# A change to a kernel

A Trainium2 kernel in raw Bass. Each change is traced through the code before it is run; then its result is given, and at the end why.

## The inputs

From the reference program:

~~~python
D_MODEL = 2048
BATCH = 1
SEQ = 512
DEPTH = 1
CHUNK = 64
EPS = 1e-6
SSM_WIDTH = D_MODEL // 4
SSM_GROUP = 16
SSM_GROUPS = SSM_WIDTH // SSM_GROUP
SSM_STATE = 64
MLSTM_WIDTH = D_MODEL - SSM_WIDTH
MLSTM_HEADS = 4
MLSTM_HEAD_DIM = MLSTM_WIDTH // MLSTM_HEADS
CONV_WIDTH = 4
PEER_HEADS = 8
PEER_QUERY_DIM = 256
PEER_NKEYS = 128
PEER_TOPK = 16
PEER_EXPERTS = PEER_NKEYS * PEER_NKEYS
PEER_TOKEN_BLOCK = 128
IN_SPLITS = (SSM_WIDTH, MLSTM_WIDTH, MLSTM_WIDTH, MLSTM_HEADS, MLSTM_HEADS, D_MODEL, D_MODEL)
IN_WIDTH = sum(IN_SPLITS)
IN_OFFSETS = tuple(int(o) for o in np.cumsum(IN_SPLITS)[:-1])
kernel_name = 'hybrid_s5_mlstm_peer_block'
~~~

The reference program's inputs, by name, type and shape:

~~~text
x: float32 [1, 512, 2048]
norm1_g: float32 [1, 2048]
w_in: float32 [1, 2048, 7688]
lam_re: float32 [1, 32, 64]
lam_im: float32 [1, 32, 64]
log_dt: float32 [1, 32]
b_re: float32 [1, 32, 64, 16]
b_im: float32 [1, 32, 64, 16]
c_re: float32 [1, 32, 16, 64]
c_im: float32 [1, 32, 16, 64]
d_skip: float32 [1, 512]
w_glu: float32 [1, 512, 4096]
conv_w: float32 [1, 4, 1536]
conv_b: float32 [1, 1536]
w_q: float32 [1, 4, 384, 384]
w_k: float32 [1, 4, 384, 384]
w_v: float32 [1, 4, 384, 384]
b_i: float32 [1, 4]
b_f: float32 [1, 4]
mh_gain: float32 [1, 1536]
mlstm_skip: float32 [1, 1536]
w_mlstm_out: float32 [1, 1536, 2048]
w_out: float32 [1, 2048, 2048]
norm2_g: float32 [1, 2048]
w_query: float32 [1, 2048, 2048]
key1: float32 [1, 8, 128, 128]
key2: float32 [1, 8, 128, 128]
expert_u: float32 [1, 16384, 2048]
expert_v: float32 [1, 16384, 2048]
norm_f_g: float32 [2048]
~~~

## The kernel

This version passes the check below. Parts that the changes do not touch are left out, as marked.

~~~python
from contextlib import ExitStack
import numpy as np
import concourse.bass as bass
from concourse import mybir
ALU = mybir.AluOpType
ACT = mybir.ActivationFunctionType
AX_X = mybir.AxisListType.X
F32 = mybir.dt.float32
F32R = mybir.dt.float32r
I32 = mybir.dt.int32
U32 = mybir.dt.uint32
P = 128
T = 512
D = 2048
KC = D // P
SSM_W, ML_W, HEADS, HD = 512, 1536, 4, 384
SC, MC, HC = SSM_W // P, ML_W // P, HD // P
TB = T // P
STATE, GROUP, GROUPS = 64, 16, 32
PH, NKEY, TOPK = 8, 128, 16
# ... lines 21 to 24 left out
U_HEAD = 108
U_FILL = U_HEAD + 6 * PH
U_HOT = U_FILL + 4
GROUPS_E = 32
TD = T - P
BLOCKS = TD // 32
N_UP = 4 * GROUPS_E
N_FILL, N_HOT = 4 * PH, 4 * PH + 4
N_PLAIN = N_HOT + 4 * BLOCKS
U_PLAIN = U_HOT + 4 * BLOCKS
U_DOWN = U_FILL + N_UP - N_FILL
# ... lines 36 to 39 left out
SLOTS = PH * TOPK
BATCH = 9
O_GLU, O_QKV, O_YB, O_WO, O_UP = 60, 92, 132, 148, 164
V_G1, V_G2, V_GF, V_DSKIP, V_CW, V_CB, V_GAIN, V_SKIP = 0, 16, 32, 48, 52, 100, 112, 124
V_LRE, V_LIM, V_LDT, V_BI, V_BF, N_VEC = 136, 152, 168, 184, 185, 186
LOG2E, LN2_HI, LN2_LO = 1.4426950408889634, 0.693359375, -2.12194440e-4
# ... lines 46 to 52 stand in the diff
        base = (nc.sbuf_base + 63) // 64 * 64
        room = nc.sbuf_usable_end - base
        def S(name, shape, dt, kb):
            size = 4 * int(np.prod(shape[1:]))
            assert kb * 1024 + size <= room, (name, kb * 1024 + size, room)
            return nc.alloc_sbuf_tensor_at(name, shape, dt, offset=base + int(kb * 1024))
        def sem(name):
            return ctx.enter_context(nc.semaphore(name))
# ... lines 61 to 63 left out
        vec = S("vec", [P, N_VEC], F32, 202)
        ones = S("ones", [P, P], F32, 202.75)
        ones_r = S("ones_r", [P, P], F32R, 203.25)
        ident = S("ident", [P, P], F32, 203.75)
        tri = S("tri", [P, P], F32, 204.25)
        iota = S("iota", [P, P], F32, 204.75)
        rs = S("rs", [P, T], F32, 205.25)
# ... lines 71 to 73 left out
        xt = S("xt", [P, 2, T], F32, 184)
# ... lines 75 to 127 left out
        gcol = S("gcol", [P, TB], F32, 200)
# ... lines 129 to 134 left out
        h2 = S("h2", [P, KC, T], F32, 48)
        t_hi = S("t_hi", [P, KC, T], F32R, 96)
        t_lo = S("t_lo", [P, KC, T], F32R, 128)
        key_hi = S("key_hi", [P, PH, 2, NKEY], F32R, 160)
        key_lo = S("key_lo", [P, PH, 2, NKEY], F32R, 168)
        key_raw = S("key_raw", [P, PH, 2, NKEY], F32, 188)
# ... lines 141 to 143 left out
        v12 = S("v12", [P, 2, TB, TOPK], F32, 197)
        i12u = S("i12u", [P, 2, TB, TOPK], U32, 197.5)
        i12 = S("i12", [P, 2, TB, TOPK], F32, 198)
        cand = S("cand", [P, TB, TOPK, TOPK], F32, 88)
        eq = S("eq", [P, TB * TOPK, TOPK], F32, 92)
        tv = S("tv", [P, TB, TOPK], F32, 198.5)
# ... lines 150 to 155 stand in the diff
        sgl = S("sgl", [P, 2, T], F32, 192)
        slot_t = S("slot_t", [P, 2, T], F32, 82)
        gate_hi = S("gate_hi", [P, T], F32R, 80)
# ... lines 159 to 178 left out
        mm = [bank("mm0"), bank("mm1")]
        sb_ = [bank("sc0"), bank("sc1")]
        dn, st = bank("dn"), bank("st")
# ... lines 182 to 185 left out
        vo2 = [vo, [mm[0], mm[1], dn, st]]
# ... lines 187 to 197 left out
        proj_done, proj_free = sem("proj_done"), sem("proj_free")
# ... lines 199 to 202 left out
        xn_done, ahi_done = sem("xn_done"), sem("ahi_done")
        alo_done = [sem("alo_done0"), sem("alo_done1")]
# ... lines 205 to 233 left out
        up_out, up_in = [sem("up_out0"), sem("up_out1")], [sem("up_in0"), sem("up_in1")]
        h2_out, h2_in, g_in = sem("h2_out"), sem("h2_in"), sem("g_in")
        gated_done, acthi_done, actlo_done = sem("gated_done"), sem("acthi_done"), sem("actlo_done")
        v_done, v_free, half_done = sem("v_done"), sem("v_free"), sem("half_done")
# ... lines 238 to 243 stand in the diff
        dve_step, pool_step = sem("dve_step"), sem("pool_step")
        s5_step, ml_step, pk_step = sem("s5_step"), sem("ml_step"), sem("pk_step")
        waited = sem("waited")
# ... lines 247 to 249 left out
        def _(sp):
# ... lines 251 to 265 left out
            for g in range(GROUPS_D - 1):
                for v in range(8):
                    load_down(g, v)
                    if v == 0:
                        sp.wait_ge(proj_done, O_UP + N_UP)
# ... lines 271 to 274 left out
                    sp.wait_ge(up_out[v % 2], 64 * g + 16 * (v // 2) + 80)
# ... lines 276 to 283 left out
        def _(pool):
# ... lines 285 to 289 left out
            pool.dma_start(vec[:], a["vecs"]).then_inc(vec_in, 16)
# ... lines 291 to 302 left out
            with pool.Fori(0, KC // 2) as p:
                pool.wait_ge(ahi_done, 2 * p + 2)
                pool.tensor_tensor(hn_lo[:, 2 * p + 1, :], x[:, 2 * p + 1, :], hn_hi[:, 2 * p + 1, :].bitcast(F32),
                                   ALU.subtract).then_inc(alo_done[1], 1)
# ... lines 307 to 309 left out
            pool.wait_ge(proj_free, SC)
            with pool.Fori(0, SC) as c:
# ... lines 312 to 321 left out
                for k in range(4):
# ... lines 323 to 328 left out
                    pool.tensor_tensor(rin[:, 1, :], ptmp[:, 0, :], ptmp[:, 1, :], ALU.subtract).then_inc(prot_done, 1)
# ... lines 330 to 346 left out
            def conv_lo(h, c):
                pool.wait_ge(xchi_done, 3 * h + c + 1)
                pool.tensor_tensor(xc_lo[:, 3 * h + c, :], xcf[:, c % 2, :],
                                   xc_hi[:, 3 * h + c, :].bitcast(F32), ALU.subtract).then_inc(xclo_done, 1)
            for c in range(HC):
                conv_lo(0, c)
            def glu_block(p, b):
                pool.wait_ge(proj_free, O_GLU + 4 * p + 2 * b + 2)
# ... lines 355 to 439 left out
            with pool.Fori(0, KC // 2 - 1) as p:
                for b in range(2):
                    add_square(0, 2 * p + b, sq, b)
                    pool.wait_ge(proj_free, O_WO + 2 * p + b + 1)
# ... lines 444 to 446 left out
            def next_lo(m, k):
                nm, nk = (m, 1) if k == 0 else (m + 1, 0)
                pool.wait_ge(hi_done, 2 * nm + nk + 1)
                pool.tensor_tensor(wlo[:, nk, :], raw[:, nk, :], whi[:, nk, :].bitcast(F32), ALU.subtract)\
# ... lines 451 to 463 stand in the diff
                    for tb in range(TB):
                        e = eqs[r][:, tb * TOPK:(tb + 1) * TOPK, :]
                        last = pool.tensor_tensor(
                            e, e, i12[:, r, tb, :].unsqueeze(1).to_broadcast([P, TOPK, TOPK]), ALU.mult)
                    last.then_inc(eqm_done, 1)
            def head_lo(hd, units):
                for n in units:
                    next_lo(U_HEAD // 2 + 3 * hd + n // 2, n % 2)
            head_lo(0, range(1, 6))
            with pool.Fori(1, PH) as hd:
# ... lines 474 to 476 left out
            next_lo(U_FILL // 2, 0)
            indices(PH - 1)
            for jj in (1, 2, 3):
                next_lo((U_FILL + jj) // 2, jj % 2)
            pool.wait_ge(hot_used, 8 + 16 * BLOCKS)
            pool.dma_start(h2[:], h2_d).then_inc(h2_in, 16)
# ... lines 483 to 486 left out
            def load_up(n, k):
                pool.wait_ge(up_out[k], 16 * (n // 2) + 16)
# ... lines 489 to 493 left out
            pool.wait_ge(proj_done, O_UP + N_UP)
            pool.wait_ge(idx_done, 1)
            pool.wait_ge(ev_out, 16 * N_UP)
# ... lines 497 to 509 left out
            for k in range(2):
                pool.wait_ge(up_out[k], 16 * (N_UP // 2))
# ... lines 512 to 517 left out
            pool.wait_ge(gated_done, N_UP)
# ... lines 519 to 522 left out
        def _(act):
            def met():
                act.wait_ge(const_done, 4)
            def split_hi(m, k, free=None):
# ... lines 527 to 529 left out
                act.activation(whi[:, k, :], raw[:, k, :], ACT.Copy).then_inc(hi_done, 1)
            def next_hi(m, k, free):
                nm, nk = (m, 1) if k == 0 else (m + 1, 0)
                split_hi(nm, nk, free)
            def root(r):
                act.wait_ge(ms_done, r + 1)
                act.activation(rs[:], ms[:], ACT.Ln).then_inc(ln_done, 1)
                act.wait_ge(ln_done, r + 1)
                act.activation(rs[:], rs[:], ACT.Exp, scale=-0.5).then_inc(rt_done, 1)
            act.wait_ge(const_done, 4)
            act.activation(ones_r[:], ones[:], ACT.Copy).then_inc(onesr_done, 1)
# ... lines 541 to 548 left out
            with act.Fori(0, KC) as d:
                met()
                act.wait_ge(xn_done, d + 1)
                act.activation(hn_hi[:, d, :], x[:, d, :], ACT.Copy).then_inc(ahi_done, 1)
            for nu in range(SC):
                next_hi(nu // 2, nu % 2, (proj_done, nu))
                act.wait_ge(proj_done, nu + 1)
                act.activation(uT[:, nu, :], mm[nu % 2][:], ACT.Copy).then_inc(proj_free, 1)
            def spilled(m, k, func):
                next_hi(m, k, (proj_done, 2 * m + k))
                act.wait_ge(proj_done, 2 * m + k + 1)
                act.wait_ge(stage_out[k], 16 * (m - U_XM // 2))
                act.activation(stage[:, k, :], mm[k][:], func).then_inc(proj_free, 1)
                act.wait_ge(proj_free, 2 * m + k + 1)
# ... lines 563 to 567 left out
            act.activation(gt[0:HEADS, 2, :], gt[0:HEADS, 1, :], ACT.Exp, scale=-1.0).then_inc(ge_sem, 1)
# ... lines 569 to 572 left out
            act.activation(gout[0:HEADS, 2, :], gt[0:HEADS, 0, :], ACT.Exp, scale=-1.0).then_inc(gates_done, 1)
            for k in range(2):
                spilled(U_GA // 2 - 1, k, ACT.Sigmoid)
            with act.Fori(0, SC) as c:
                for k in range(4):
                    m = U_GA // 2 + 4 * c + k
                    spilled(m, 0, ACT.Sigmoid)
                    for r in range(2):
# ... lines 581 to 584 left out
                        act.activation(bus[:, r, :], sb_[r][:], ACT.Copy).then_inc(bus_done, 1)
                    spilled(m, 1, ACT.Sigmoid)
                act.wait_ge(yp_done, c + 1)
                act.activation(dtmp[:, 0, :], dtmp[:, 0, :], ACT.Gelu_apprx_tanh).then_inc(yg_done, 1)
                met()
                act.wait_ge(yg_done, c + 1)
                act.activation(y_hi[:, c, :], dtmp[:, 0, :], ACT.Copy).then_inc(yhi_done, 1)
            def conv_high(h, c):
# ... lines 593 to 598 left out
                act.activation(xc_hi[:, 3 * h + c, :], xcf[:, c % 2, :], ACT.Copy).then_inc(xchi_done, 1)
# ... lines 600 to 605 left out
            with act.Fori(0, 4) as q:
                for k in range(2):
                    for b in range(2):
                        act.wait_ge(proj_done, O_GLU + 8 * q + 4 * k + 2 * b + 2)
                        act.wait_ge(proj_free, O_GLU + 8 * q + 4 * k + 2 * b - 2)
                        act.activation(sgt[:, b, :], (mm, pv)[b][1][:], ACT.Sigmoid).then_inc(sg_done, 1)
                    split_hi(U_GLU // 2 + q + 1, k, (proj_done, O_GLU + 8 * q + 4 * k + 4))
            def xm_high(h):
                act.wait_ge(xm_in, 16 * h + 16)
                for c in range(HC):
                    act.activation(xm_hi[:, c, :], xmr[:, c, :], ACT.Copy).then_inc(xmhi_done, 1)
# ... lines 617 to 620 left out
            def tail_root(h):
                act.wait_ge(msd_done, h + 1)
                act.activation(rs[:], rd[:], ACT.Ln).then_inc(vln_done, 1)
                act.wait_ge(vln_done, h + 1)
                act.activation(rs[:], rs[:], ACT.Exp, scale=-0.5).then_inc(std_done, 1)
            def tail_high(h):
                for c in range(HC):
                    met()
                    act.wait_ge(hf_done, 3 * h + c + 1)
                    act.activation(xc_hi[:, 3 * h + c, :], hh[:, c, :], ACT.Copy).then_inc(hfhi_done, 1)
            def head(h, first, last):
                def qkv(j):
                    act.wait_ge(proj_done, O_QKV + 10 * h + j + 1)
                    src, scale = mm[j % 2][:], HD ** -0.5 if 3 <= j < 6 else 1.0
                    dst = q_hi[:, j, :] if j < 3 else k_hi[:, j - 3, :] if j < 6 else v_hi[:, j - 6, :]
                    act.activation(dst, src if j < 6 else src[:, 0:HD], ACT.Copy, scale=scale).then_inc(qkv_hi_done, 1)
# ... lines 637 to 639 left out
                def weighted_high(s):
                    act.wait_ge(pf_done, 4 * h + s + 1)
                    act.activation(p_hi[:, s, P * s:T], pf[:, s % 2, 0:T - P * s], ACT.Copy).then_inc(phi_done, 1)
# ... lines 643 to 671 left out
                split_hi(U_QKV // 2 + h + 1, 0, (proj_done, O_QKV + 10 * h + 10))
# ... lines 673 to 677 left out
                if not first:
                    tail_high(h - 1)
            act.wait_ge(proj_done, O_QKV)
# ... lines 681 to 688 left out
            def merged_high(p, k, split=True):
                if split:
                    next_hi(U_YB // 2 + p, k, (proj_done, O_YB + 2 * p + k))
                met()
                act.wait_ge(mt_done, 2 * p + k + 1)
                act.activation(mg_hi[:, 2 * p + k, :], mt[:, k, :], ACT.Copy).then_inc(mghi_done, 1)
# ... lines 695 to 701 left out
            act.activation(key_hi[:], key_raw[:], ACT.Copy).then_inc(khi_done, 1)
            with act.Fori(0, KC // 2) as p:
                for k in range(2):
                    next_hi(U_WO // 2 + p, k, (proj_done, O_WO + 2 * p + k))
# ... lines 706 to 728 stand in the diff
                for k in range(2):
                    if k or not first:
                        next_hi(m, k, (proj_done, O_UP + 4 * hd) if k == 0 else (qp_done, 2 * hd + 1))
                    act.wait_ge(qp_done, 2 * hd + k + 1)
                    act.wait_ge(sco_done, 2 * hd)
                    act.activation(qq_hi[:, k, :], pv[k][:], ACT.Copy).then_inc(qhi_done, 1)
            def ups(hd):
                m = U_HEAD // 2 + 3 * hd
                for jj in range(4):
                    next_hi(m + 1 + jj // 2, jj % 2,
                            (qp_done, 2 * hd + 2) if jj == 0 else (proj_done, O_UP + 4 * hd + jj))
                    stored_up(2 * hd + jj // 2, jj % 2)
                    gather_rows(hd, jj)
            def softmax_exp(hd):
                act.wait_ge(gsub_done, hd + 1)
                act.activation(ge[:], ge[:], ACT.Exp).then_inc(gexp_done, 1)
            queries(0, first=True)
            act.wait_ge(klo_done, 1)
            ups(0)
            with act.Fori(1, PH) as hd:
                queries(hd)
                softmax_exp(hd - 1)
# ... lines 751 to 760 stand in the diff
                        act.activation(gate_hi[:, 0:TD] if v == 0 else slot_t[:, v - 1, 0:TD],
                                       (dn, pv[0], pv[1])[v][:, 0:TD], ACT.Copy).then_inc(trc_done, 1)
            with act.Fori(0, BLOCKS // 2) as r2:
                for s2 in range(2):
                    block_no = 2 * r2 + s2
                    act.wait_ge(gst_out[s2], 16 * r2)
                    for s in range(4):
                        m, n = U_HOT // 2 + 2 * block_no + s // 2, 4 * block_no + s
                        next_hi(m, s % 2, (proj_done, O_UP + N_HOT + n))
                        for b in range(4):
                            act.wait_ge(hot_used, 8 + 4 * n + b + 1)
                            act.activation(gst[:, s2, :, 8 * s + 2 * b:8 * s + 2 * b + 2],
                                           bank_parts[b][:, :, 0, :].rearrange("p t j -> p j t"), ACT.Copy)\
                                .then_inc(gcopy_done, 1)
                        stored_up(N_HOT // 2 + 2 * block_no + s // 2, s % 2)
                        gather_rows(N_HOT // 4 + block_no, s)
                    act.wait_ge(gps_free, 4 + 16 * block_no + 16)
                    act.dma_start(g_d[block_no], gst[:, s2, :, :]).then_inc(gst_out[s2], 16)
            def act_high(par, v, n):
                act.wait_ge(gated_done, n + 1)
                act.activation(actb[:, par, 0, v, :], gl[:, v % 2, :], ACT.Copy).then_inc(acthi_done, 1)
            with act.Fori(0, (U_DOWN - 8 - U_PLAIN) // 4) as r:
                for s in range(4):
                    m, k = U_PLAIN // 2 + 2 * r + s // 2, s % 2
                    next_hi(m, k, (proj_done, O_UP + N_FILL - U_FILL + 2 * m + k))
                    stored_up(m - (U_FILL - N_FILL) // 2, k)
                    gather_rows(N_PLAIN // 4 + r, s)
            for v in range(8):
                m, k = U_DOWN // 2 - 4 + v // 2, v % 2
                next_hi(m, k, (proj_done, O_UP + N_FILL - U_FILL + 2 * m + k))
                stored_up(m - (U_FILL - N_FILL) // 2, k)
# ... lines 792 to 799 left out
            act.wait_ge(proj_done, O_UP + N_UP)
# ... lines 801 to 807 left out
            for v in range(8):
                if v < 7:
                    down_hi(GROUPS_D - 1, v)
                if v >= 6:
                    for d in range(8 * v - 48, 8 * v - 40):
# ... lines 813 to 815 left out
                        act.activation(sqf[:, d % 2, :], h2[:, d, :], ACT.Square).then_inc(sq_done, 1)
            root(2)
        @block.vector
        def _(dve):
# ... lines 820 to 826 left out
                def one(ins, wait=True, apart=False):
                    k[0] += 1
                    ins.then_inc(s, 1)
                    if wait:
                        dve.wait_ge(s, at + k[0])
                    if apart:
                        carrier()
                return one, k
            def carrier():
                dve.sem_inc(waited, 1)
# ... lines 837 to 840 left out
            def next_lo(m, k):
                nm, nk = (m, 1) if k == 0 else (m + 1, 0)
                split_lo(nm, nk)
# ... lines 844 to 854 left out
            def cols(v0, nv):
                return vec[:, v0:v0 + nv].rearrange("p (d o) -> p d o", o=1)
            dve.wait_ge(vec_in, 16)
            norm_scale(0)
            def xn(d):
                dve.scalar_tensor_tensor(x[:, d, :], x[:, d, :], cols(V_G1, KC)[:, d, :], rs[:],
                                         ALU.mult, ALU.mult).then_inc(xn_done, 1)
            def xlo(d):
                dve.wait_ge(ahi_done, d + 1)
                dve.tensor_tensor(hn_lo[:, d, :], x[:, d, :], hn_hi[:, d, :].bitcast(F32), ALU.subtract)\
                    .then_inc(alo_done[0], 1)
# ... lines 866 to 977 left out
            gi, g1, g2, gf = (gt[0:HEADS, i, :] for i in range(4))
# ... lines 979 to 1001 left out
            dve.tensor_tensor(gi, g1, g2, ALU.add).then_inc(ge_sem, 1)
            for k in range(2):
                next_lo(U_GA // 2 - 1, k)
            with dve.Fori(0, SC) as c:
                one, count = stepper(s5_step, S5_STEPS * c)
                dve.wait_ge(chunk_done, c + 1)
                for k in range(4):
# ... lines 1009 to 1014 left out
                    for lv in range(9):
# ... lines 1016 to 1019 left out
                        one(dve.scalar_tensor_tensor(tc_[:, w:2 * w], tc_[:, 0:w], pcos, dtmp[:, 0, 0:w],
                                                     ALU.mult, ALU.subtract), wait=False)
# ... lines 1022 to 1043 left out
                    dve.tensor_tensor(rout[:, 0, :], dtmp[:, 0, :], dtmp[:, 1, :], ALU.subtract).then_inc(out_r_done, 1)
                dve.wait_ge(out_r_done, 4 * c + 4)
                dve.wait_ge(cm_done, 4 * c + 4)
                dve.scalar_tensor_tensor(dtmp[:, 0, :], uc[:], rc[:, 4:5], dn[:], ALU.mult, ALU.add).then_inc(yp_done, 1)
# ... lines 1048 to 1067 left out
            with dve.Fori(0, 4) as q:
                for k in range(2):
                    for b in range(2):
# ... lines 1071 to 1073 left out
                        dve.tensor_tensor(vt[:, b, :], (mm, pv)[b][0][:], sgt[:, b, :], ALU.mult).then_inc(proj_free, 2)
# ... lines 1075 to 1080 left out
            def variance(h):
                dve.wait_ge(var_done, h + 1)
                dve.tensor_scalar(rd[:], dn[:], 1.0 / HD, EPS, ALU.mult, ALU.add).then_inc(msd_done, 1)
            def scale(one, h, last):
# ... lines 1085 to 1087 left out
            def finish(one, h):
# ... lines 1089 to 1095 left out
                for c in range(HC):
                    dve.wait_ge(hfhi_done, 3 * h + c + 1)
                    dve.tensor_tensor(xc_lo[:, 3 * h + c, :], hh[:, c, :], xc_hi[:, 3 * h + c, :].bitcast(F32),
                                      ALU.subtract).then_inc(hflo_done, 1)
            def head(one, h, first, last):
                def qkv(j):
# ... lines 1102 to 1111 left out
                    ins.then_inc(proj_free, 1)
# ... lines 1113 to 1122 left out
                def weighted_low(s):
                    dve.wait_ge(phi_done, 4 * h + s + 1)
                    dve.tensor_tensor(p_lo[:, s, P * s:T], pf[:, s % 2, 0:T - P * s],
                                      p_hi[:, s, P * s:T].bitcast(F32), ALU.subtract).then_inc(plo_done, 1)
# ... lines 1127 to 1179 left out
            with dve.Fori(1, HEADS - 1) as h:
                one, count = stepper(ml_step, steps0 + ML_STEPS * (h - 1))
                head(one, h, False, False)
                assert count[0] == ML_STEPS, count
            one, count = stepper(ml_step, steps0 + ML_STEPS * (HEADS - 2))
# ... lines 1185 to 1187 left out
            scale(one, HEADS - 1, True)
            finish(one, HEADS - 1)
            def merge(p, k, split=True):
                if split:
                    next_lo(U_YB // 2 + p, k)
                dve.wait_ge(yl_in[k], 32 * p + 32)
                dve.wait_ge(proj_done, O_YB + 2 * p + k + 1)
                dve.tensor_tensor(mt[:, k, :], mm[k][:], sbl[:, k, :], ALU.mult).then_inc(proj_free, 1)
                dve.wait_ge(proj_free, O_YB + 2 * p + k + 1)
                dve.tensor_tensor(mt[:, k, :], mt[:, k, :], yal[:, k, :], ALU.add).then_inc(mt_done, 1)
                dve.wait_ge(mghi_done, 2 * p + k + 1)
                dve.tensor_tensor(mg_lo[:, 2 * p + k, :], mt[:, k, :], mg_hi[:, 2 * p + k, :].bitcast(F32),
                                  ALU.subtract).then_inc(mglo_done, 1)
# ... lines 1201 to 1205 left out
            with dve.Fori(0, KC // 2) as p:
                for k in range(2):
                    next_lo(U_WO // 2 + p, k)
# ... lines 1209 to 1223 stand in the diff
                one(dve.max_index(io_[:, 0:8], vo_[:, 0:8], vals), wait=False)
                one(dve.match_replace(tw[:, 0:width], vo_[:, 0:8], vals, NEG_BIG), apart=True)
                one(dve.max(vo_[:, 8:16], tw[:, 0:width]), apart=True)
                one(dve.max_index(io_[:, 8:16], vo_[:, 8:16], tw[:, 0:width]), apart=True)
            def query_lo(hd):
                for k in range(2):
                    dve.wait_ge(qhi_done, 2 * hd + k + 1)
# ... lines 1231 to 1248 stand in the diff
                one(dve.tensor_copy(ab[:], ab_u[:]))
                for r in range(2):
                    dve.wait_ge(sco_free, 2 * hd + 2)
# ... lines 1252 to 1257 stand in the diff
                one(dve.reciprocal(gz[:, 1, :], gz[:, 0, :]))
                one(dve.tensor_tensor(slot[:, 0, :, hd, :], ge[:], gz[:, 1, :].unsqueeze(2)
                                      .to_broadcast([P, TB, TOPK]), ALU.mult), wait=False)
                for r in range(2):
                    dve.wait_ge(eqm_done, 2 * hd + r + 1)
                    dve.tensor_reduce(slot[:, 1 + r, :, hd, :], eqs[r].rearrange("p (b k) a -> p b k a", b=TB),
# ... lines 1264 to 1269 stand in the diff
                one, count = stepper(pk_step, PICK_STEPS + PK_STEPS * (hd - 1))
                query_lo(hd)
                gates(one, hd - 1)
# ... lines 1273 to 1279 stand in the diff
            dve.wait_ge(slot_done, 2 * PH)
            gate_g, i_g, j_g = (slot[:, v, TB - 1, :, :].rearrange("p h k -> p (h k)") for v in range(3))
            step(dve.tensor_tensor(idx_f[:, 0, :], iota[:], ident[:], ALU.mult))
# ... lines 1283 to 1285 left out
            dve.scalar_tensor_tensor(idx_e[:], idx_f[:, 0, :], float(T), tok[:].to_broadcast([P, SLOTS]),
                                     ALU.mult, ALU.add)
            step(dve.tensor_scalar(idx_f[:, 1, :], j_g, 1.5, 0.25, ALU.subtract, ALU.mult))
# ... lines 1289 to 1295 left out
            iota_b = iota[:].unsqueeze(1).to_broadcast([P, 8, P])
            dve.wait_ge(h2_out, 16)
            lo_cols = gate_lo[:].rearrange("p (n w) -> p n w", w=8)
            def hot_rows(n8, b):
                dve.wait_ge(hot_used, 4 * n8 + 4)
                dve.tensor_tensor(hot_j[:, b, :, :], iota_b, j_cols[:, n8, :].unsqueeze(2).to_broadcast([P, 8, P]),
                                  ALU.is_equal).then_inc(hotj_done, 1)
                dve.tensor_tensor(hot_i[:, b, :, :], iota_b, i_cols[:, n8, :].unsqueeze(2).to_broadcast([P, 8, P]),
                                  ALU.is_equal)
                dve.wait_ge(hotj_done, n8 + 1)
                dve.tensor_tensor(hot_jg[:, b, :, 0, :], hot_j[:, b, :, :],
                                  g_cols[:, n8, :].unsqueeze(2).to_broadcast([P, 8, P]), ALU.mult)
                dve.tensor_tensor(hot_jg[:, b, :, 1, :], hot_j[:, b, :, :],
                                  lo_cols[:, n8, :].unsqueeze(2).to_broadcast([P, 8, P]), ALU.mult)\
# ... lines 1310 to 1314 left out
                    dve.tensor_tensor(part, part, bank_parts[b][:, :, 1, :].rearrange("p t j -> p j t"), ALU.add)\
                        .then_inc(gps_free, 1)
            dve.sem_inc(gps_free, 4)
# ... lines 1318 to 1335 stand in the diff
                                  ALU.mult).then_inc(gated_done, 1)
            def act_low(par, v, n):
                dve.wait_ge(acthi_done, n + 1)
                dve.tensor_tensor(actb[:, par, 1, v, :], gl[:, v % 2, :], actb[:, par, 0, v, :].bitcast(F32),
                                  ALU.subtract).then_inc(actlo_done, 1)
            def down_lo(g, v):
                split_lo((U_DOWN + v + 1) // 2 + 4 * g, (v + 1) % 2)
            def add_down(g, q):
                for b in range(4):
                    dve.wait_ge(v_done, 16 * g + 4 * q + b + 1)
                    dve.tensor_tensor(h2[:, 4 * q + b, 0:TD], h2[:, 4 * q + b, 0:TD], vo2[q % 2][b][:, 0:TD],
                                      ALU.add).then_inc(v_free, 1)
            def weigh(s, b, fill, first=False):
                dve.wait_ge(gv_in[b], 16 * fill)
                if first:
# ... lines 1351 to 1372 left out
                    if slots:
                        for c in (range(2) if v == 0 else range(v + 1, v + 2)):
                            weigh(BATCH * (g - 1) + c, c % 3, 3 * (g - 1) + c // 3 + 1, peeled and c == 0)
# ... lines 1376 to 1384 stand in the diff
            dve.wait_ge(h2_in, 16)
            down_group(0, False)
            down_group(1, True, peeled=True)
            with dve.Fori(2, GROUPS_D - 1) as g:
                down_group(g, True)
            def add_gathered():
                for b in range(4):
                    dve.wait_ge(acct_done, b + 1)
                    dve.tensor_tensor(h2[:, 4 * b:4 * b + 4, TD:T], h2[:, 4 * b:4 * b + 4, TD:T],
# ... lines 1394 to 1409 left out
            for d in range(KC):
                dve.scalar_tensor_tensor(fin[:, d, :], h2[:, d, :], vec[:, V_GF + d:V_GF + d + 1], rs[:],
                                         ALU.mult, ALU.mult).then_inc(fin_done, 1)
        @block.tensor
        def _(pe):
# ... lines 1415 to 1420 left out
            def proj(m, k, o, rh, rl, kc=KC, b=None, c0=0, wait=True):
                if wait:
                    pe.wait_ge(lo_done, 2 * m + k + 1)
                pe.wait_ge(proj_free, o - 1)
# ... lines 1425 to 1427 left out
                last.then_inc(proj_done, 1)
            def sum_squares(r):
                pe.wait_ge(qsum_done, (KC + 1) * r)
                pe.matmul(st[:], ones[:], sq_sum[:], start=True, stop=True).then_inc(ssq_done, 1)
# ... lines 1432 to 1436 left out
            for d in range(KC):
                pe.wait_ge(alo_done[d % 2], d // 2 + 1)
                last = mm3(mm[0][:], *w(0, P * d), hn_hi[:, d, :], hn_lo[:, d, :], d == 0, d == KC - 1)
            last.then_inc(proj_done, 1)
# ... lines 1441 to 1443 left out
            last.then_inc(proj_done, 1)
# ... lines 1445 to 1476 left out
            pe.wait_ge(proj_free, O_GLU)
            with pe.Fori(0, 4) as q:
                for k in range(2):
                    pe.wait_ge(lo_done, U_GLU + 2 * q + k + 1)
                    for j in range(4):
                        pe.wait_ge(proj_free, O_GLU + 8 * q + 4 * k + 2 * (j // 2) - 2)
# ... lines 1483 to 1485 left out
                        last.then_inc(proj_done, 1)
# ... lines 1487 to 1497 left out
            def head(h, first):
                ma = U_QKV // 2 + h
                o = O_QKV + 10 * h
                def qk(j):
                    pe.wait_ge(proj_free, o + j - 1)
# ... lines 1503 to 1505 left out
                    last.then_inc(proj_done, 1)
                def value(s):
                    pe.wait_ge(proj_free, o + 6 + s - 1)
# ... lines 1509 to 1512 left out
                    last.then_inc(proj_done, 1)
# ... lines 1514 to 1535 left out
                pe.wait_ge(proj_free, o + 6)
# ... lines 1537 to 1549 left out
                pe.wait_ge(proj_free, o + 10)
                pe.wait_ge(pv_free, 3 * h)
                pe.wait_ge(hc_done, 3 * h)
                for c in range(HC):
                    cs = slice(P * c, P * c + P)
                    for s in range(TB):
                        last = mm3(heads_out[c][:, P * s:T], v_hi[:, s, cs], v_lo[:, s, cs],
                                   p_hi[:, s, P * s:T], p_lo[:, s, P * s:T], s == 0, s == TB - 1)
# ... lines 1558 to 1562 left out
            def merged(k, chunks):
                for d in chunks:
                    last = mm3(mm[k][:], *w(k, P * d), xc_hi[:, d, :], xc_lo[:, d, :], d == 0, d == MC - 1)
# ... lines 1566 to 1574 left out
            for k in range(2):
                merged(k, range(MC - HC, MC)).then_inc(proj_done, 1)
            with pe.Fori(1, KC // 2) as p:
                for k in range(2):
                    proj(U_YB // 2 + p, k, O_YB + 2 * p + k, xc_hi, xc_lo, MC)
            pe.wait_ge(mglo_done, KC)
# ... lines 1581 to 1597 stand in the diff
                    pe.wait_ge(qlo_done, 2 * hd + k + 1)
                    pe.wait_ge(sco_free, 2 * hd)
                    for tb in range(TB):
                        ts_ = slice(P * tb, P * tb + P)
                        last = mm3(sb_[k][:, ts_], qq_hi[:, k, ts_], qq_lo[:, k, ts_],
                                   key_hi[:, hd, k, :], key_lo[:, hd, k, :], True, True)
# ... lines 1604 to 1609 stand in the diff
                    pe.wait_ge(qlo_done, 2 * PH)
                    for v in range(3):
                        for tb in range(TB - 1):
                            last = pe.transpose((dn, pv[0], pv[1])[v][:, P * tb:P * tb + P],
                                                slot[:, v, tb, :, :].rearrange("p h k -> p (h k)"), ident[:])
                        last.then_inc(tr_done, 1)
                proj((U_FILL + jj) // 2, jj % 2, O_UP + N_FILL + jj, t_hi, t_lo)
            pe.sem_inc(hot_used, 8)
            with pe.Fori(0, BLOCKS) as r:
                for s in range(4):
                    m, k, n = U_HOT // 2 + 2 * r + s // 2, s % 2, 4 * r + s
                    pe.wait_ge(lo_done, 2 * m + k + 1)
                    pe.wait_ge(proj_free, O_UP + N_HOT + n - 1)
                    for d in range(KC):
                        last = mm3(mm[k][:], *w(k, P * d), t_hi[:, d, :], t_lo[:, d, :], d == 0, d == KC - 1)
# ... lines 1625 to 1633 left out
                    last.then_inc(proj_done, 1)
            with pe.Fori(U_PLAIN // 2, U_DOWN // 2) as m:
                for k in range(2):
                    proj(m, k, O_UP + N_FILL - U_FILL + 2 * m + k, t_hi, t_lo)
# ... lines 1638 to 1654 left out
            pe.sem_inc(v_free, 8)
            with pe.Fori(0, GROUPS_D - 1) as g:
                for v in range(8):
                    if v == 2:
                        pe.wait_ge(proj_free, O_UP + N_UP)
# ... lines 1660 to 1722 left out
def _s5_tables(i):
    b_tab = np.zeros((SC + 1, P, 2, P), np.float32)
    c_tab = np.zeros((P, 2, 16, 32), np.float32)
    for g in range(GROUPS):
        c, k, half = g // 8, g // 2 % 4, g % 2
# ... lines 1728 to 1755 left out
~~~

## The check

Each version is built for the chip and then run in the instruction-level simulator with its race detector on. The run must end, and the outputs must be finite and agree with the reference within bounds. A version can fail by a data race, a semaphore race, a deadlock, NaN or inf, wrong values, a read of memory that it has not written, or a refusal by the build. The simulator fills memory that was never written with NaN and refuses most reads of bytes that still belong to an earlier tile. The race detector takes semaphore waits and drains, with what follows from them, as order. Queue order serves between TensorE's matmuls and transposes, except in the row-tile case below; on another engine it does not order a compute instruction's write after an earlier compute instruction's read, whatever the distance. It also counts as data races, when nothing orders them, two engines on one PSUM bank and 32-partition quadrant, reads included; two matmuls from different row tiles of one tiling mode into one bank and quadrant; and two Pool instructions in which different Q7 cores both read or both write the same 16 partitions, the cores being counted from each operand's start partition. A wait on an engine's compute instruction covers its earlier compute instructions. Most reads of SBUF or PSUM bytes last written under another tensor's name are refused, padding included.

## Change 1, to the kernel above

~~~diff
--- before.py
+++ after.py
@@ -46,7 +46,7 @@
 ROUND = 12582912.0
 HALF_PI = (1.5703125, 4.837512969970703125e-4, 7.54978995489188216e-8)
 NEG_BIG = -3.0e38
-S5_STEPS, ML_STEPS, PK_STEPS, PICK_STEPS = 164, 23, 67, 64
+S5_STEPS, ML_STEPS, PK_STEPS, PICK_STEPS = 164, 23, 68, 65
 def build(nc, a, out_d):
     ctx = ExitStack()
     with ctx:
@@ -150,6 +150,7 @@
         pos = S("pos", [P, TB, TOPK], U32, 198.75)
         ab_u = S("ab_u", [P, 2, TB, TOPK], U32, 199)
         ab = S("ab", [P, 2, TB, TOPK], F32, 199.5)
+        rst = S("rst", [P, TB], F32, 200.5)
         ge = S("ge", [P, TB, TOPK], F32, 200)
         gz = S("gz", [P, 2, TB], F32, 200.25)
         slot = S("slot", [P, 3, TB, PH, TOPK], F32, 176)
@@ -238,6 +239,7 @@
         idx_done, el_in, ac_done, acc_done = sem("idx_done"), sem("el_in"), sem("ac_done"), sem("acc_done")
         gv_in = [sem(f"gv_in{i}") for i in range(3)]
         acct_done, acct_free = sem("acct_done"), sem("acct_free")
+        rs_ready, rst_done, gelu_done = sem("rs_ready"), sem("rst_done"), sem("gelu_done")
         gn_in, upn_in = sem("gn_in"), [sem("upn_in0"), sem("upn_in1")]
         ev_out = sem("ev_out")
         fin_done, fin_out = sem("fin_done"), sem("fin_out")
@@ -451,13 +453,10 @@
                     .then_inc(lo_done, 1)
             pool.wait_ge(proj_free, O_UP)
             pool.dma_start(h2_d, h2[:]).then_inc(h2_out, 16)
+            next_lo(U_HEAD // 2, 0)
             pool.wait_ge(khi_done, 1)
+            pool.wait_ge(alo_done[1], KC)
             pool.tensor_tensor(key_lo[:], key_raw[:], key_hi[:].bitcast(F32), ALU.subtract).then_inc(klo_done, 1)
-            next_lo(U_HEAD // 2, 0)
-            with pool.Fori(0, KC // 2) as p:
-                pool.wait_ge(ahi_done, KC + 2 * p + 2)
-                pool.tensor_tensor(t_lo[:, 2 * p + 1, :], xt[:, 1, :], t_hi[:, 2 * p + 1, :].bitcast(F32),
-                                   ALU.subtract).then_inc(alo_done[1], 1)
             def indices(hd):
                 for r in range(2):
                     pool.wait_ge(eq_done, 2 * hd + r + 1)
@@ -706,23 +705,23 @@
                     act.wait_ge(qsum_done, 2 * p + k)
                     act.wait_ge(proj_free, O_WO + 2 * p + k + 1)
                     act.activation(sq[:, k, :], h2[:, 2 * p + k, :], ACT.Square).then_inc(sq_done, 1)
+            g2 = vec[:, V_G2:V_G2 + KC]
+            act.wait_ge(proj_done, O_UP)
+            for d in range(KC):
+                act.wait_ge(proj_free, O_WO + d + 1)
+                act.activation(t_hi[:, d, :], h2[:, d, :], ACT.Copy, scale=g2[:, d:d + 1]).then_inc(ahi_done, 1)
+                if d == 7:
+                    next_hi(U_HEAD // 2, 0, (proj_done, O_UP))
             root(1)
-            next_hi(U_HEAD // 2, 0, (proj_done, O_UP))
-            with act.Fori(0, KC // 2) as p:
-                for k in range(2):
-                    met()
-                    act.wait_ge(xn_done, KC + 2 * p + k + 1)
-                    act.activation(t_hi[:, 2 * p + k, :], xt[:, k, :], ACT.Copy).then_inc(ahi_done, 1)
             ev_dst = ev_d.rearrange("(g i j) (q c) -> g q i j c", i=P, j=4, q=4)
             def gather_rows(g, q):
                 act.dma_start(ev_dst[g, q], a["stream"][U_DOWN + 4 * g + q].rearrange("i (j c) -> i j c", j=4))\
                     .then_inc(ev_out, 16)
             def stored_up(half, k):
                 n = 2 * half + k
-                act.wait_ge(proj_done, O_UP + n + 1)
-                act.wait_ge(up_out[k], 16 * half)
-                act.activation(sgl[:, k, :], mm[k][:], ACT.Gelu_apprx_tanh).then_inc(proj_free, 1)
                 act.wait_ge(proj_free, O_UP + n + 1)
+                act.activation(sgl[:, k, :], sgl[:, k, :], ACT.Gelu_apprx_tanh).then_inc(gelu_done, 1)
+                act.wait_ge(gelu_done, n + 1)
                 act.dma_start(up_d[n], sgl[:, k, :]).then_inc(up_out[k], 16)
             def queries(hd, first=False):
                 m = U_HEAD // 2 + 3 * hd
@@ -751,10 +750,10 @@
                 ups(hd)
             for jj in range(4):
                 next_hi((U_FILL + jj) // 2, jj % 2, (proj_done, O_UP + N_FILL + jj))
+                if jj == 1:
+                    softmax_exp(PH - 1)
                 stored_up((N_FILL + jj) // 2, jj % 2)
                 gather_rows(PH, jj)
-                if jj == 1:
-                    softmax_exp(PH - 1)
                 if jj == 2:
                     for v in range(3):
                         act.wait_ge(tr_done, v + 1)
@@ -1209,15 +1208,17 @@
                     dve.wait_ge(xr_in[k], 16 * p + 16)
                     dve.wait_ge(proj_done, O_WO + 2 * p + k + 1)
                     dve.tensor_tensor(h2[:, 2 * p + k, :], mm[k][:], xres[:, k, :], ALU.add).then_inc(proj_free, 1)
+            for d in range(KC):
+                dve.wait_ge(ahi_done, KC + d + 1)
+                dve.scalar_tensor_tensor(t_lo[:, d, :], h2[:, d, :], vec[:, V_G2 + d:V_G2 + d + 1],
+                                         t_hi[:, d, :].bitcast(F32), ALU.mult, ALU.subtract).then_inc(alo_done[d % 2], 1)
             norm_scale(1)
-            with dve.Fori(0, KC // 2) as p:
-                for k in range(2):
-                    dve.wait_ge(alo_done[k], KC // 2 + p)
-                    dve.scalar_tensor_tensor(xt[:, k, :], h2[:, 2 * p + k, :], cols(V_G2, KC)[:, 2 * p + k, :], rs[:],
-                                             ALU.mult, ALU.mult).then_inc(xn_done, 1)
-                dve.wait_ge(ahi_done, KC + 2 * p + 1)
-                dve.tensor_tensor(t_lo[:, 2 * p, :], xt[:, 0, :], t_hi[:, 2 * p, :].bitcast(F32), ALU.subtract)\
-                    .then_inc(alo_done[0], 1)
+            dve.sem_inc(rs_ready, 1)
+            def scaled_up(half, k):
+                n = 2 * half + k
+                dve.wait_ge(proj_done, O_UP + n + 1)
+                dve.wait_ge(up_out[k], 16 * half)
+                dve.tensor_tensor(sgl[:, k, :], mm[k][:], rs[:], ALU.mult).then_inc(proj_free, 1)
             def top16(one, vals, vo_, io_):
                 width = vals.shape[-1]
                 one(dve.max(vo_[:, 0:8], vals), apart=True)
@@ -1231,18 +1232,21 @@
                     dve.tensor_tensor(qq_lo[:, k, :], pv[k][:], qq_hi[:, k, :].bitcast(F32), ALU.subtract)\
                         .then_inc(qlo_done, 1)
             def picks(one, hd):
+                scaled_up(2 * hd, 0)
                 for k in range(2):
                     dve.wait_ge(sco_done, 2 * hd + k + 1)
                     carrier()
                     for tb in range(TB):
                         top16(one, sb_[k][:, tb * NKEY:(tb + 1) * NKEY], v12[:, k, tb, :], i12u[:, k, tb, :])
                     dve.tensor_copy(i12[:, k, :, :], i12u[:, k, :, :]).then_inc(sco_free, 1)
+                    scaled_up(2 * hd + (k + 1) // 2, (k + 1) % 2)
                 one(dve.tensor_tensor(cand[:], v12[:, 0, :, :].unsqueeze(3).to_broadcast([P, TB, TOPK, TOPK]),
                                       v12[:, 1, :, :].unsqueeze(2).to_broadcast([P, TB, TOPK, TOPK]), ALU.add),
                     apart=True)
                 for tb in range(TB):
                     top16(one, cand[:, tb, :, :].rearrange("p a b -> p (a b)"), tv[:, tb, :], pos[:, tb, :])
-                dve.tensor_tensor(ge[:], tv[:], tv[:, :, 0:1].to_broadcast([P, TB, TOPK]), ALU.subtract)\
+                one(dve.tensor_tensor(ge[:], tv[:], tv[:, :, 0:1].to_broadcast([P, TB, TOPK]), ALU.subtract))
+                dve.tensor_tensor(ge[:], ge[:], rst[:].unsqueeze(2).to_broadcast([P, TB, TOPK]), ALU.mult)\
                     .then_inc(gsub_done, 1)
                 one(dve.tensor_scalar(ab_u[:, 0, :, :], pos[:], 4, None, ALU.logical_shift_right), wait=False)
                 one(dve.tensor_scalar(ab_u[:, 1, :, :], pos[:], 15, None, ALU.bitwise_and))
@@ -1252,6 +1256,7 @@
                     dve.tensor_tensor(eqs[r], iota[:, 0:TOPK].unsqueeze(1).to_broadcast([P, TB * TOPK, TOPK]),
                                       ab[:, r, :, :].rearrange("p b k -> p (b k)").unsqueeze(2)
                                       .to_broadcast([P, TB * TOPK, TOPK]), ALU.is_equal).then_inc(eq_done, 1)
+                scaled_up(2 * hd + 1, 1)
             def gates(one, hd):
                 dve.wait_ge(gexp_done, hd + 1)
                 one(dve.tensor_reduce(gz[:, 0, :], ge[:], AX_X, ALU.add))
@@ -1264,6 +1269,8 @@
                                       AX_X, ALU.add).then_inc(slot_done, 1)
             one, count = stepper(pk_step, 0)
             query_lo(0)
+            dve.wait_ge(rst_done, 1)
+            dve.tensor_copy(rst[:], dn[:].rearrange("p (b t) -> p b t", b=TB)[:, :, 0])
             picks(one, 0)
             assert count[0] == PICK_STEPS, count
             with dve.Fori(1, PH) as hd:
@@ -1273,7 +1280,10 @@
                 picks(one, hd)
                 assert count[0] == PK_STEPS, count
             one, count = stepper(pk_step, PICK_STEPS + PK_STEPS * (PH - 1))
+            scaled_up(N_FILL // 2, 0)
             gates(one, PH - 1)
+            scaled_up(N_FILL // 2, 1)
+            scaled_up(N_FILL // 2 + 1, 0)
             dve.wait_ge(trc_done, 3)
             dve.tensor_tensor(gate_lo[:, 0:TD], dn[:, 0:TD], gate_hi[:, 0:TD].bitcast(F32), ALU.subtract)\
                 .then_inc(glo_done, 1)
@@ -1318,18 +1328,21 @@
             dve.wait_ge(glo_done, 1)
             dve.wait_ge(lo_done, U_HOT + 1)
             hot_rows(0, 0)
+            scaled_up(N_FILL // 2 + 1, 1)
             with dve.Fori(0, BLOCKS // 2 - 1) as r:
                 for i in range(8):
                     m = U_HOT // 2 + 4 * r + i // 2
                     next_lo(m, i % 2)
                     hot_rows(8 * r + i + 1, (i + 1) % 2)
                     gather(8 * r + i, i // 4, i % 4)
+                    scaled_up(N_HOT // 2 + 4 * r + i // 2, i % 2)
             for i in range(8):
                 r = BLOCKS // 2 - 1
                 next_lo(U_HOT // 2 + 4 * r + i // 2, i % 2)
                 if i < 7:
                     hot_rows(8 * r + i + 1, (i + 1) % 2)
                 gather(8 * r + i, i // 4, i % 4)
+                scaled_up(N_HOT // 2 + 4 * r + i // 2, i % 2)
             def gate(par, v, n):
                 g3 = gl[:, v % 2, :].rearrange("p (n t) -> p n t", n=BLOCKS)
                 dve.tensor_tensor(g3, g3, gg[:, par, :, :].rearrange("p n (j t) -> p n j t", j=8)[:, :, v, :],
@@ -1376,9 +1389,11 @@
             with dve.Fori(U_PLAIN // 2, U_DOWN // 2 - 4) as m:
                 for k in range(2):
                     next_lo(m, k)
+                    scaled_up(m - (U_FILL - N_FILL) // 2, k)
             dve.wait_ge(g_in, 16)
             for v in range(8):
                 next_lo(U_DOWN // 2 - 4 + v // 2, v % 2)
+                scaled_up(N_UP // 2 - 4 + v // 2, v % 2)
                 dve.wait_ge(up_in[v % 2], 16 * (v // 2) + 16)
                 gate(0, v, v)
                 act_low(1, v, v)
@@ -1581,17 +1596,23 @@
             with pe.Fori(0, KC // 2) as p:
                 for k in range(2):
                     proj(U_WO // 2 + p, k, O_WO + 2 * p + k, mg_hi, mg_lo)
-            sum_squares(1)
-            with pe.Fori(0, PH) as hd:
+            def query_head(hd, first=False):
                 m = U_HEAD // 2 + 3 * hd
                 for k in range(2):
                     pe.wait_ge(lo_done, 2 * m + k + 1)
                     pe.wait_ge(qlo_done, 2 * hd)
                     for d in range(KC):
-                        if k == 0:
+                        if first and k == 0:
                             pe.wait_ge(alo_done[d % 2], KC // 2 + d // 2 + 1)
                         last = mm3(pv[k][:], *w(k, P * d), t_hi[:, d, :], t_lo[:, d, :], d == 0, d == KC - 1)
                     last.then_inc(qp_done, 1)
+                    if first and k == 0:
+                        sum_squares(1)
+                if first:
+                    pe.wait_ge(rs_ready, 1)
+                    for tb in range(TB):
+                        last = pe.transpose(dn[:, P * tb:P * tb + P], rs[:, P * tb:P * tb + P], ident[:])
+                    last.then_inc(rst_done, 1)
                 proj(m + 1, 0, O_UP + 4 * hd, t_hi, t_lo)
                 pe.wait_ge(klo_done, 1)
                 for k in range(2):
@@ -1604,6 +1625,9 @@
                     last.then_inc(sco_done, 1)
                 for jj in (1, 2, 3):
                     proj(m + 1 + jj // 2, jj % 2, O_UP + 4 * hd + jj, t_hi, t_lo)
+            query_head(0, first=True)
+            with pe.Fori(1, PH) as hd:
+                query_head(hd)
             for jj in range(4):
                 if jj == 3:
                     pe.wait_ge(slot_done, 2 * PH)
~~~

### Trace

1. The diff, hunk by hunk.
- Constants: `PK_STEPS` 67→68, `PICK_STEPS` 64→65.
- SBUF: new `rst` [P,4] F32 at 200.5 KiB.
- Semaphores: `rs_ready`, `rst_done`, `gelu_done`.
- Pool: `next_lo(U_HEAD // 2, 0)` moves ahead of `key_lo`; `key_lo` gains a wait on `alo_done[1]`; the Pool half of `t_lo` goes.
- Scalar engine: `t_hi` comes from `h2` times gain, before `root(1)`; `stored_up` runs Gelu in place on `sgl`; `softmax_exp(PH - 1)` moves ahead of one `stored_up`.
- Vector engine: all of `t_lo`, without `rs`; new `scaled_up` (mm bank times `rs` into `sgl`, `proj_free`); `ge` times `rst`; `scaled_up` calls throughout the up phase.
- TensorE: `query_head` peeled for head 0, with `sum_squares(1)` after its first query and four transposes of `rs` into `dn`.

2. Algebra. Is moving `rs` past the matmuls exact? `rs` is per token and positive. Query scores are linear in `t`, so top 16 keeps its order, and `(tv - tv0) * rst` restores the softmax argument. The up product has tokens along the free axis and is multiplied by `rs[:]` before Gelu. `rs` comes from a matmul with `ones`, so each partition holds the same row; `pe.transpose(dn[:, P * tb:...], rs[:, P * tb:...], ident[:])` puts the value of token 128·tb+i on partition i in every column, and `[:, :, 0]` takes it. Scores also have the token on the partition. This agrees.

3. Step counts. `picks` gains exactly one `one(...)`, the subtraction for `ge`; the multiply uses `gsub_done`. 64+1=65 and 67+1=68. The in-place multiply follows a wait on the subtraction.

4. Space. `ge` takes 256 bytes from 200 to 200.25, `gz` 32 bytes from 200.25, `rst` 16 bytes from 200.5. `gcol` is 16 bytes at 200. No printed tensor meets `rst`. The left-out allocations cannot be tested, including whether one reuses the `rs` range, 205.25 to 207.25, during the up phase.

5. `t_hi` written earlier. Could TensorE still be reading what lies at 96..160? `act.wait_ge(proj_done, O_UP)` stands before the loop, so every WO matmul has finished. `t_lo` follows through `ahi_done` KC+d+1. The locations of `sq` and `mg_hi` are left out. `vec` was waited for by the vector engine before `xn_done`, which the scalar engine waited on. A [P,1] scale is a legal ACTIVATE operand by the Trainium skill's "ScalarE: Activation LUTs".

6. `alo_done[1]` now has two incrementing engines. First phase: Pool, 8 increments. Second: vector engine, 8 for odd d. Can a wait be met by the wrong ones? TensorE waits for 8+d//2+1, and the second set starts only after `proj_done` O_UP, far behind the first products that needed all 8. Pool's wait for KC=16 is reached at d=15. Even d gives `alo_done[0]` its last 8.

7. Start-up cycle? TensorE's first query needs `alo_done` and lo 109. After it, `sum_squares(1)` feeds `norm_scale(1)`, which follows the vector engine's `t_lo` loop; `root(1)` follows the scalar engine's `t_hi` loop. Unit 109's high part is issued at d==7, its low part by Pool before `key_lo`, so the second query proceeds. `norm_scale` is left out; its first use is followed directly by reads of `rs`, and `rs_ready` sits in that same place. TensorE then transposes. Nothing there waits on a later item.

8. `dn`. The vector engine copies it after `rst_done`; the next printed TensorE write to it is after `slot_done` 2·PH. That instruction follows the copy and many waited vector instructions, so the read is covered. `rst` is read after `one` waits on later vector instructions, which cover the uncounted copy.

9. `sgl` against `key_raw`. `sgl` is 192..196, `key_raw` 188..196. Formerly the scalar engine wrote `sgl` after `act.wait_ge(klo_done, 1)`. Now `scaled_up(0, 0)` writes it and the vector engine has no such wait; `proj(m + 1, 0, ...)` also precedes TensorE's `klo_done` wait. Can the write overtake Pool's read? m=54, so this projection waits for `lo_done` 2·55+1=111. Pool supplies 110 with `next_lo(U_HEAD // 2, 0)`, then `key_lo`, then 111 with the first unit of `head_lo(0, range(1, 6))`. A wait on 111 covers the earlier `key_lo`, and `proj_done` O_UP+1 carries that to the vector engine. `key_hi`'s read is covered through `khi_done`. Closed by unit 110 being made after `key_lo`.

10. Coverage of units. Head hd: 4hd, 4hd+1, 4hd+2, 4hd+3; head 7 ends at 31. Fill: 32, 33, 34, then 35 after `hot_rows(0, 0)`. Hot: BLOCKS=12, five looped groups plus one give 36..83. Plain: m from 104 to 121, n=2(m-62)+k gives 84..119. Last: 120..127. Each is released once, in order.

11. `sgl` reuse. `scaled_up` waits for `up_out[k]` at 16·half, the completed DMA of n-2. Gelu waits for `proj_free` O_UP+n+1; the DMA waits for `gelu_done` n+1. Unit 0 waits for 0, unit 62 for 16·31, unit 127 for 16·63. The multiply has one PSUM and one SBUF input, which is legal.

12. Deadlock in the head loop. TensorE unit n waits for unit n-2 to be freed. In head hd≥1 the vector engine runs `query_lo`, `gates(hd - 1)`, `picks`. `softmax_exp(hd - 1)` precedes `ups(hd)`, so `gexp_done` arrives. Unit 4hd+1 is taken after the first score bank; its high weights come at jj=0 before `stored_up`, and of the vector engine's work in this head both score products need only both `qlo_done`. Unit 4hd+3 is taken after the equality products, its weights at jj=2, after `stored_up` of 4hd+1. The next queries wait on `stored_up` of 4hd+3, released at the end of `picks`. No cycle.

13. Tail of the heads. `gates(one, PH - 1)` precedes release of unit 33, and `stored_up` of 33 waits on it. With the old order `softmax_exp(PH - 1)` would come too late; the diff places it first, so `gexp_done` 8 is met. Unit 34 is released before `trc_done`, so the scalar engine passes `stored_up` at jj=2 and reaches its copies. TensorE at jj=3 waits for `slot_done` 16, given by `gates`, then `proj_free` O_UP+34, met.

14. Unit 35 is released after `hot_rows(0, 0)`, which needs `lo_done` U_HOT+1 and `hot_used`. The high part of U_HOT is issued at jj=3 before that `stored_up`; `hot_used` 8 follows the jj=3 projection, which needs no release of 35. Good.

15. Hot loop, i=0: `next_lo` needs the high part issued first in the scalar engine's s=0; it got past unit 35. `gather` comes before `scaled_up`, and the scalar copies come before `stored_up`. Trip i=4 repeats it; i=7 of the last group makes U_PLAIN's low part first. In the plain and last loops `next_lo` precedes `scaled_up`, and the scalar engine issues `next_hi` before `stored_up`. The hot matmul lines are left out; their release order on the vector side is unchanged.

16. Weighing. No printed line yields a fault. The riskiest new access is the vector write of `sgl` over `key_raw`, closed by `lo_done` 111 coming after `key_lo`. The remaining doubt is in unseen allocations sharing bytes with the longer-lived `rs` or with the earlier `t_hi` writes. The forecast is a pass.

Verdict before the run: it passes the check (chance of passing: 82 in 100).

### Result

The version passed the check. It also gave the right result on a Trainium2 chip.

## Why change 1 passed

A near version deadlocked:

~~~text
DeadlockException: Deadlock detected!
simulate(): machine quiescent with 13 timeline(s) still parked — deadlock:
  Core 0: DVE waits for ACT, ACT waits for DVE.
  The program has branches, so an instruction said to be still to come may never run.
  Core 0: DVE is stuck at I-7267 (TensorReduce, kernel.py:1262): gexp_done (Sem199) is 7 and must be >= 8. ACT I-3853 (Activation, kernel.py:743) would add 1, but comes 4 instructions after I-3848, where ACT is stuck.
[cut]
~~~

From that version to this one:

~~~diff
--- before.py
+++ after.py
@@ -751,8 +751,8 @@
             for jj in range(4):
                 next_hi((U_FILL + jj) // 2, jj % 2, (proj_done, O_UP + N_FILL + jj))
+                if jj == 1:
+                    softmax_exp(PH - 1)
                 stored_up((N_FILL + jj) // 2, jj % 2)
                 gather_rows(PH, jj)
-                if jj == 1:
-                    softmax_exp(PH - 1)
                 if jj == 2:
                     for v in range(3):
~~~

The up results now leave their PSUM bank through the vector engine: `scaled_up` increments `proj_free`, and the scalar engine's `stored_up` waits for it. This ties the two engines together most tightly at the end of the heads. The vector engine runs `gates(one, PH - 1)` before `scaled_up(N_FILL // 2, 1)`, which frees unit 33. `gates` begins with a wait for `gexp_done` 8, given only by `softmax_exp(PH - 1)`. The scalar engine must therefore issue that Exp before `stored_up` of unit 33. The line that does so is `softmax_exp(PH - 1)` under `if jj == 1:`, placed ahead of `stored_up`.

The near version has it behind `stored_up` and `gather_rows`. Its message fits: the vector engine is stuck at the TensorReduce in `gates`, with `gexp_done` 7 where 8 is needed. The missing increment, I-3853, comes 4 instructions after I-3848, where the scalar engine is stuck. The printed part of the message does not name the semaphore that I-3848 waits for, only that the scalar engine waits for the vector engine; it is likely `proj_free` at O_UP+34, that is 198, from `scaled_up` of unit 33. The rule comes from the code's waits and from in-order issue on each engine. The original kernel could keep the Exp later because its `stored_up` waited for `proj_done` from TensorE and freed the bank itself.

The trace in hindsight. The forecast was right. Step 13 decided it: it says that with the old order `softmax_exp(PH - 1)` "would come too late", which the near run shows. The counts hold: units 0 to 127 are each freed once; the hot units are 36 to 83 and the plain ones 84 to 119; `key_lo` is issued between the `lo_done` increments 110 and 111. Step 4's doubt about unseen allocations over `rs`, and step 5's about those over `t_hi`, rested on left-out lines; the simulator pass settles them for the checker. Steps 7 and 15 also leaned on unseen lines, `norm_scale` and the hot matmuls. Step 16 ranked the `sgl` write over `key_raw` as riskiest, though step 13's ordering was the tighter one.

To carry over. When the release of a PSUM bank moves to another engine, list that engine's waits ahead of each release. Check that the engine consuming the release issues whatever satisfies them before its own wait, especially in peeled tails where the order differs from the loop.
